# Respacing the per-tile embedding and output-gate jobs (transposes, `pg`, `pe` and their DVE takes) across the PEER steps of the static plan

A Trainium2 kernel in raw Bass, reviewed for correctness before it was run.

## The reference

~~~python
import math
import jax, jax.numpy as jnp
from jax import lax
import numpy as np
D_MODEL = 1024
BATCH = 1
SEQ = 512
DEPTH = 1
DEC_BATCH = 8
DEC_SEQ = 1
PAST_LEN = 4096
PAGE_SIZE = 128
PLE_DIM = 256
A_WIDTH = D_MODEL
A_GROUPS = 8
A_GROUP_DIM = A_WIDTH // A_GROUPS
A_CHUNK = 128
GLA_HEADS = 4
GLA_DK = D_MODEL // 2 // GLA_HEADS
GLA_DV = D_MODEL // GLA_HEADS
GLA_RANK = 16
GLA_TAU = 16.0
GLA_CHUNK = 16
PEER_HEADS = 8
PEER_NKEYS = 128
PEER_N = PEER_NKEYS * PEER_NKEYS
PEER_DKEY = 256
PEER_TOPK = 16
PEER_BLOCK = 128
DEEPNORM_ALPHA = (2.0 * DEPTH) ** 0.25
DEEPNORM_BETA = (8.0 * DEPTH) ** -0.25
LN_EPS = 1e-5
IN_SIZES = (A_WIDTH, A_WIDTH, GLA_HEADS * GLA_DK, GLA_HEADS * GLA_DK, GLA_HEADS * GLA_DV, GLA_HEADS * GLA_DV, GLA_RANK, D_MODEL, D_MODEL)
IN_COLS = sum(IN_SIZES)
kernel_name = 'hybrid_gmlp_gla_peer_decoder_step'
def _layernorm(x, g, b):
    xf = x.astype(jnp.float32)
    mu = jnp.mean(xf, axis=-1, keepdims=True)
    var = jnp.mean(jnp.square(xf - mu), axis=-1, keepdims=True)
    return ((xf - mu) * lax.rsqrt(var + LN_EPS) * g + b).astype(x.dtype)
def _chunk_spatial_gate(u, v, w_s, b_s):
    bsz, L, _ = v.shape
    c = min(L, A_CHUNK)
    n = L // c
    mask = jnp.tril(jnp.ones((c, c), dtype=bool))
    w = jnp.where(mask, w_s[:, :c, :c], 0)
    vc = v.reshape(bsz, n, c, A_GROUPS, A_GROUP_DIM)
    z = jnp.einsum('gts,bnsgd->bntgd', w, vc) + b_s[:, :c].T[:, :, None]
    return u * z.reshape(bsz, L, A_WIDTH)
def _gla_chunk(S, qkvg):
    q, k, v, g = qkvg
    c = q.shape[1]
    b = jnp.cumsum(g, axis=1)
    o_inter = jnp.einsum('bthk,bhkv->bthv', q * jnp.exp(b), S)
    mask = jnp.tril(jnp.ones((c, c), dtype=bool))[None, :, :, None, None]
    diff = b[:, :, None] - b[:, None, :]
    decay = jnp.where(mask, jnp.exp(jnp.minimum(diff, 0.0)), 0.0)
    att = jnp.einsum('bthk,bshk,btshk->bhts', q, k, decay)
    o = o_inter + jnp.einsum('bhts,bshv->bthv', att, v)
    b_last = b[:, -1]
    S_new = jnp.exp(b_last)[..., None] * S + jnp.einsum('bshk,bshv->bhkv', k * jnp.exp(b_last[:, None] - b), v)
    return S_new, o
def _gla(q, k, v, g, S0):
    bsz, L = q.shape[:2]
    c = math.gcd(L, GLA_CHUNK)
    n = L // c
    def to_chunks(t):
        return jnp.moveaxis(t.reshape(bsz, n, c, *t.shape[2:]), 1, 0)
    S_fin, o = lax.scan(_gla_chunk, S0, (to_chunks(q), to_chunks(k), to_chunks(v), to_chunks(g)))
    o = jnp.moveaxis(o, 0, 1).reshape(bsz, L, GLA_HEADS, GLA_DV)
    return o, S_fin
def _peer(x, w_q, keys, u_tab, v_tab):
    bsz, L, d = x.shape
    T = bsz * L
    blk = math.gcd(T, PEER_BLOCK)
    half = PEER_DKEY // 2
    keys_f = keys.astype(jnp.float32)
    def block(xb):
        q = (xb @ w_q).reshape(blk, PEER_HEADS, 2, half).astype(jnp.float32)
        mu = jnp.mean(q, axis=-1, keepdims=True)
        q = (q - mu) * lax.rsqrt(jnp.mean(jnp.square(q - mu), axis=-1, keepdims=True) + LN_EPS)
        s = jnp.einsum('thpd,hpnd->thpn', q, keys_f)
        s1, i1 = lax.top_k(s[:, :, 0], PEER_TOPK)
        s2, i2 = lax.top_k(s[:, :, 1], PEER_TOPK)
        cand = (s1[..., :, None] + s2[..., None, :]).reshape(blk, PEER_HEADS, PEER_TOPK * PEER_TOPK)
        sc, ci = lax.top_k(cand, PEER_TOPK)
        e1 = jnp.take_along_axis(i1, ci // PEER_TOPK, axis=-1)
        e2 = jnp.take_along_axis(i2, ci % PEER_TOPK, axis=-1)
        idx = e1 * PEER_NKEYS + e2
        gate = jax.nn.softmax(sc, axis=-1)
        h = jax.nn.gelu(jnp.einsum('thkd,td->thk', u_tab[idx], xb).astype(jnp.float32))
        w = (gate * h).astype(xb.dtype)
        return jnp.einsum('thk,thkd->td', w, v_tab[idx])
    y = lax.map(block, x.reshape(T // blk, blk, d))
    return y.reshape(bsz, L, d)
def _layer(x, p, S0, w_in, w_s, b_s, ln_v_g, ln_v_b, w_gk, b_gk, gla_norm_g, w_br_a, w_br_b, w_o,
           ln1_g, ln1_b, peer_wq, peer_keys, peer_u, peer_v, ln2_g, ln2_b, w_pe, w_pg):
    bsz, L, _ = x.shape
    proj = x @ w_in
    splits = np.cumsum(IN_SIZES)[:-1].tolist()
    ua, va, q, k, v, r, gk_low, g_a, g_b = jnp.split(proj, splits, axis=-1)
    va_n = _layernorm(jax.nn.gelu(va), ln_v_g, ln_v_b)
    y_a = _chunk_spatial_gate(jax.nn.gelu(ua), va_n, w_s, b_s)
    qf = q.reshape(bsz, L, GLA_HEADS, GLA_DK).astype(jnp.float32) * (GLA_DK ** -0.5)
    kf = k.reshape(bsz, L, GLA_HEADS, GLA_DK).astype(jnp.float32)
    vf = v.reshape(bsz, L, GLA_HEADS, GLA_DV).astype(jnp.float32)
    log_a = jax.nn.log_sigmoid((gk_low @ w_gk + b_gk).astype(jnp.float32)).reshape(bsz, L, GLA_HEADS, GLA_DK) / GLA_TAU
    o, S_new = _gla(qf, kf, vf, log_a, S0.astype(jnp.float32))
    o = o * lax.rsqrt(jnp.mean(jnp.square(o), axis=-1, keepdims=True) + LN_EPS) * gla_norm_g.astype(jnp.float32)
    y_b = jax.nn.silu(r) * o.reshape(bsz, L, GLA_HEADS * GLA_DV).astype(x.dtype)
    m = jax.nn.sigmoid(g_a) * (y_a @ w_br_a) + jax.nn.sigmoid(g_b) * (y_b @ w_br_b)
    x1 = _layernorm(DEEPNORM_ALPHA * x + m @ w_o, ln1_g, ln1_b)
    x2 = _layernorm(DEEPNORM_ALPHA * x1 + _peer(x1, peer_wq, peer_keys, peer_u, peer_v), ln2_g, ln2_b)
    x3 = x2 + (p @ w_pe) * jax.nn.sigmoid(x2 @ w_pg)
    c = min(L, A_CHUNK)
    return x3, S_new, va_n[:, L - c:]
def setup_inputs(seed: int = 0) -> dict:
    key = jax.random.key(seed)
    ks = jax.random.split(key, 32)
    def nrm(k, shape, scale):
        return jax.random.normal(k, shape, jnp.float32) * scale
    return {
        'x_prompt': nrm(ks[0], (BATCH, SEQ, D_MODEL), 1.0),
        'x_sample': nrm(ks[1], (DEC_BATCH, DEC_SEQ, D_MODEL), 1.0),
        'state_gla': nrm(ks[2], (DEPTH, DEC_BATCH, GLA_HEADS, GLA_DK, GLA_DV), 0.5),
        'p_prompt': nrm(ks[3], (DEPTH, BATCH, SEQ, PLE_DIM), 1.0),
        'p_sample': nrm(ks[4], (DEPTH, DEC_BATCH, DEC_SEQ, PLE_DIM), 1.0),
        'w_in': nrm(ks[5], (DEPTH, D_MODEL, IN_COLS), D_MODEL ** -0.5),
        'w_s': nrm(ks[6], (DEPTH, A_GROUPS, A_CHUNK, A_CHUNK), A_CHUNK ** -0.5),
        'b_s': 1.0 + nrm(ks[7], (DEPTH, A_GROUPS, A_CHUNK), 0.1),
        'ln_v_g': 1.0 + nrm(ks[8], (DEPTH, A_WIDTH), 0.05),
        'ln_v_b': nrm(ks[9], (DEPTH, A_WIDTH), 0.02),
        'w_gk': nrm(ks[10], (DEPTH, GLA_RANK, GLA_HEADS * GLA_DK), GLA_RANK ** -0.5),
        'b_gk': nrm(ks[11], (DEPTH, GLA_HEADS * GLA_DK), 0.1),
        'gla_norm_g': 1.0 + nrm(ks[12], (DEPTH, GLA_DV), 0.05),
        'w_br_a': nrm(ks[13], (DEPTH, A_WIDTH, D_MODEL), A_WIDTH ** -0.5),
        'w_br_b': nrm(ks[14], (DEPTH, GLA_HEADS * GLA_DV, D_MODEL), (GLA_HEADS * GLA_DV) ** -0.5),
        'w_o': nrm(ks[15], (DEPTH, D_MODEL, D_MODEL), DEEPNORM_BETA * D_MODEL ** -0.5),
        'ln1_g': 1.0 + nrm(ks[16], (DEPTH, D_MODEL), 0.05),
        'ln1_b': nrm(ks[17], (DEPTH, D_MODEL), 0.02),
        'peer_wq': nrm(ks[18], (DEPTH, D_MODEL, PEER_HEADS * PEER_DKEY), D_MODEL ** -0.5),
        'peer_keys': nrm(ks[19], (DEPTH, PEER_HEADS, 2, PEER_NKEYS, PEER_DKEY // 2), (PEER_DKEY // 2) ** -0.5),
        'peer_u': nrm(ks[20], (DEPTH, PEER_N, D_MODEL), D_MODEL ** -0.5),
        'peer_v': nrm(ks[21], (DEPTH, PEER_N, D_MODEL), DEEPNORM_BETA),
        'ln2_g': 1.0 + nrm(ks[22], (DEPTH, D_MODEL), 0.05),
        'ln2_b': nrm(ks[23], (DEPTH, D_MODEL), 0.02),
        'w_pe': nrm(ks[24], (DEPTH, PLE_DIM, D_MODEL), PLE_DIM ** -0.5),
        'w_pg': nrm(ks[25], (DEPTH, D_MODEL, D_MODEL), D_MODEL ** -0.5),
    }
def reference(x_prompt, x_sample, state_gla, p_prompt, p_sample, w_in, w_s, b_s, ln_v_g, ln_v_b, w_gk, b_gk,
              gla_norm_g, w_br_a, w_br_b, w_o, ln1_g, ln1_b, peer_wq, peer_keys, peer_u, peer_v, ln2_g, ln2_b,
              w_pe, w_pg):
    yp, ys = x_prompt, x_sample
    gla_p, gla_s, cv_p, cv_s = [], [], [], []
    for i in range(DEPTH):
        params = (w_in[i], w_s[i], b_s[i], ln_v_g[i], ln_v_b[i], w_gk[i], b_gk[i], gla_norm_g[i], w_br_a[i],
                  w_br_b[i], w_o[i], ln1_g[i], ln1_b[i], peer_wq[i], peer_keys[i], peer_u[i], peer_v[i],
                  ln2_g[i], ln2_b[i], w_pe[i], w_pg[i])
        s0_prompt = jnp.zeros((x_prompt.shape[0], GLA_HEADS, GLA_DK, GLA_DV), jnp.float32)
        yp, sp, vp = _layer(yp, p_prompt[i], s0_prompt, *params)
        ys, ss, vs = _layer(ys, p_sample[i], state_gla[i], *params)
        gla_p.append(sp)
        gla_s.append(ss)
        cv_p.append(vp)
        cv_s.append(vs)
    return (yp, ys, jnp.stack(gla_p), jnp.stack(gla_s), jnp.stack(cv_p), jnp.stack(cv_s))
_drawn_inputs = setup_inputs
def setup_inputs(seed=0):
    import zlib
    import numpy as np
    out = dict(_drawn_inputs(seed))
    spreads = {}
    factors = {'ln_v_b': 2.857, 'ln2_b': 3.224}
    for name, (base, spread) in spreads.items():
        noise = np.random.default_rng([zlib.crc32(name.encode()), seed]).standard_normal(out[name].shape)
        drawn = base * np.exp(spread * noise) if base else spread * noise
        out[name] = __import__('jax').numpy.asarray(drawn.astype(out[name].dtype))
    for name, factor in factors.items():
        out[name] = (out[name] * factor).astype(out[name].dtype)
    return out
~~~

## The kernel before

This version passed the check below.

Parts that the change does not touch are left out, as marked.

~~~python
import math
from contextlib import ExitStack
import concourse.bass as bass
from concourse import mybir
F32 = mybir.dt.float32
U32 = mybir.dt.uint32
ALU = mybir.AluOpType
ACT = mybir.ActivationFunctionType
AX = mybir.AxisListType
D = 1024
T, S = 512, 8
N = T + S
NT = T // 128
KC = D // 128
G = 8
H, DK, DV, RANK = 4, 128, 256, 16
PH, NK, TOPK = 8, 128, 16
SLOTS = PH * TOPK
EPS = 1e-5
ALPHA = 2.0 ** 0.25
TAU = 16.0
NEG = -3.0e38
BC = 256
BLOCKS = [f"{name}{i}" for name, width in (("q", H * DK), ("k", H * DK), ("v", D), ("va", D), ("ua", D), ("r", D),
                                           ("ga", D), ("gb", D), ("bra", D), ("brb", D)) for i in range(width // BC)]
TILES = ((0, 1), (2, 3, NT))
NG = (256, 256 + S)
CW = 256 + S
RING = 4
ROUTE_PARTS = 7
AHEAD = 4
ITERS = NT * PH
UB, VB = 6, 8
LAG = 4
LATE, END = 15, ITERS - 1
FIRST_SUMS = {(1, 3): 0, (1, 6): 4, (1, 10): 8, (1, 15): 12}
FIRST_V = {(0, k + 2): k for k in range(VB)} | {(1, k + 1): k for k in range(VB, 12)} | {(1, k + 2): k for k in (12, 13)} | {
    (2, k - 14): k for k in (14, 15)}
X2_OF_FIRST = 2 * PH
PAIR = 2 * TOPK
SAMPLE_ROUTES_AT = 19
SAMPLE_DOTS_AT, SAMPLE_SUMS_AT = 26, 28
REST_AT = {0: 18, 1: 20, 2: 27, NT: 30}
def group(j):
    return 0 if j < 2 else 1
def rows(j):
    return 128 if j < NT else S
def cols(j):
    return slice(128 * j, 128 * j + rows(j))
def local(j):
    return slice(128 * (j % 2), 128 * (j % 2) + 128) if j < NT else slice(256, CW)
def columns(g, name):
    return [("job", g, name, i, c) for i in range(2 if name in ("q", "k") else 4) for c in range(2)]
def natural(g, name, i):
    return [("job", g, name, i, j) for j in TILES[g]]
def weave(a, b):
    out, done = [], 0
    for i, e in enumerate(a):
        out.append(e)
        upto = (i + 1) * len(b) // len(a)
        out += b[done:upto]
        done = upto
    return out
def spread_norm(name):
    return [("job", 1, name, i, c) for i in range(2) for c in range(2)]
def mixers(g):
    j0, j1 = TILES[g][:2]
    q = columns(g, "q")
    low, decay = [("job", g, "low", 0)], [("job", g, "decay", h) for h in range(H)]
    v = [natural(g, "v", i) for i in range(4)]
    if g:
        out = q + columns(g, "k") + low + v[0] + decay + [("soft", g)] + v[1] + [("scan", g)] + v[2] + [("decays", j0)]
        out += v[3] + [("decays", j1), ("decays", NT)]
    else:
        out = low + q[:2] + decay + [("soft", g)] + q[2:] + [("scan", g)] + columns(g, "k")
        out += v[0] + [("decays", j0)] + v[1] + [("decays", j1)] + v[2] + v[3]
    r = columns(g, "r")
    att, o, kv, ot = ({j: [("job", g, name, i, j) for i in range(2)] for j in TILES[g]} for name in ("att", "o", "kv", "ot"))
    out += [att[j0][0], r[0], o[j0][0], kv[j0][0], att[j0][1], r[1], r[2], o[j0][1], kv[j0][1], att[j1][0], r[3], r[4],
            o[j1][0], kv[j1][0], ("rms", j0), att[j1][1], r[5], r[6], o[j1][1], kv[j1][1], r[7], ("rms", j1)]
    gb = columns(g, "gb")
    gb = gb[4:] + gb[:4]
    if g:
        out += ot[j0] + [("job", g, "sk", 0, NT)] + gb[:1] + ot[j1]
        for h in range(H):
            out += [("head", h)] + [("job", g, "outer", h, pair) for pair in range(4)] + [("query", h)]
            out += gb[2 * h + 1:min(2 * h + 2, 7)] + [("job", g, "os", h, NT)] + gb[2 * h + 2:min(2 * h + 3, 7)]
        va = [natural(g, "va", i) for i in range(4)]
        out += [("rms", NT)] + gb[7:] + va[0] + ot[NT] + va[1] + va[2] + va[3]
    else:
        out += ot[j0] + gb[:1] + ot[j1] + gb[1:]
    out += columns(g, "brb")
    if g:
        out += spread_norm("normv")
    if not g:
        for i in range(4):
            out += natural(g, "va", i)
    ua = columns(g, "ua")
    vln = [("vln", j, part) for j in TILES[g] for part in range(2)]
    out += weave(ua, vln)
    out += weave(columns(g, "ga"), [("job", g, "z", half, j) for j in TILES[g] for half in range(2)])
    out += weave(columns(g, "bra"), spread_norm("norm1")) if g else columns(g, "bra")
    return out
def out_rows(g):
    return [("job", g, "wo", i, j) for i in range(4) for j in TILES[g]]
def queries(g):
    return [("job", g, "wq", i, j) for i in range(PH) for j in TILES[g]]
def cost(e):
    if e[0] == "x1":
        return 3.5
    if e[0] == "job":
        return {"low": 1.5, "decay": 1.0, "wo": 3.8, "wq": 3.8, "att": 1.2, "o": 1.6, "kv": 1.0, "ot": 1.0, "z": 2.0,
                "outer": 1.4, "os": 3.2, "sk": 1.0, "t1": 1.0, "t2": 1.0, "normv": 0.9, "norm1": 0.9}.get(e[2], 3.6)
    return 1.0
def spread_over(events, first, last):
    table, total, run = {}, sum(cost(e) for e in events), 0.0
    start = first[0] * TOPK + first[1]
    n = last[0] * TOPK + last[1] - start + 1
    for e in events:
        at = start + min(int(run / total * n), n - 1)
        table.setdefault(divmod(at, TOPK), []).append(e)
        run += cost(e)
    return table
def turn(g, name, j):
    return [("job", g, name, half, j) for half in range(2)]
def rest(j):
    return turn(1, "t2", j) + [("job", 1, w, s, j) for s in range(4) for w in ("pg", "pe")]
def choice(j, h):
    parts = [("route", j, h, part) for part in range(ROUTE_PARTS)]
    return parts[:2] + [("q turn", j, h), ("scores", j, h)] + parts[2:]
DENSE = [(2, 6), (NT, 0), (2, 7), (NT, 1), (3, 0), (3, 1), (3, 2)]
def choices_at():
    table = {}
    def put(events, step, slots):
        for e, k in zip(events, slots):
            table.setdefault(divmod(TOPK * step + k, TOPK), []).append(e)
    for r in range(1, ITERS):
        if divmod(r, PH) in DENSE:
            continue
        if r == 1:
            put(choice(0, 1)[6:], -1, (1, 3, 5))
        elif r == 2:
            put(choice(0, 2), -1, (9, 10, 11, 12, 13, 14, 16, 18, 20))
        elif r == 3:
            put(choice(0, 3), 0, (0, 2, 6, 10, 17, 19, 20, 22, 24))
        elif r == 4:
            put(choice(0, 4), 1, (4, 5, 9, 11, 14, 15, 17, 19, 21))
        elif r == 2 * PH:
            put(choice(*divmod(r, PH)), r - 3, (7, 9, 11, 13, 15, 16, 17, 19, 21))
        else:
            put(choice(*divmod(r, PH)), r - 3, (0, 2, 6, 10, 13, 14, 16, 18, 20))
    for m, at in enumerate(DENSE):
        put(choice(*at), SAMPLE_ROUTES_AT, [11 * m + k for k in (0, 1, 3, 5, 7, 8, 8, 9, 10)])
    put([("samples",)], SAMPLE_ROUTES_AT, (11 * DENSE.index((NT, 1)) + 11,))
    return table
def plan():
    x1 = [[("x1", j, part) for part in range(2)] for j in range(NT + 1)]
    wo = [[("job", 0, "wo", i, j) for i in range(4)] for j in TILES[0]]
    wq = [("job", 0, "wq", i, j) for j in TILES[0] for i in range(PH)]
    first, second = choice(0, 0), choice(0, 1)
    out = mixers(0) + wo[0] + x1[0] + wo[1][:1] + turn(0, "t1", 0) + wq[:1] + first[:2] + wq[1:2] + first[2:4]
    out += second[:2] + first[4:5] + second[2:3] + first[5:] + wo[1][1:2] + second[3:4] + wo[1][2:3] + second[4:5]
    out += wo[1][3:] + wq[2:3] + second[5:6]
    close = out_rows(1) + [e for j in TILES[1] for e in x1[j]]
    close += [e for j in TILES[1] for e in turn(1, "t1", j)]
    wq2 = queries(1)
    behind = spread_over(wq[3:PH] + turn(0, "t1", 1) + wq[PH:] + mixers(1) + close + wq2[:1], (-1, 0), (13, 6))
    behind.update(spread_over(wq2[1:], (13, 10), (15, 15)))
    behind.setdefault((END, 10), []).append(("order", NT - 1))
    for k, e in enumerate(spread_norm("norm2")):
        behind[LATE, 2 + 2 * k] = behind.get((LATE, 2 + 2 * k), []) + [e]
    takes = {}
    for (n, k), events in behind.items():
        for e in events:
            if e[:3] == ("job", 1, "wo"):
                takes.setdefault(divmod(TOPK * n + k + 1, TOPK), []).append(("take", e))
    for at, events in takes.items():
        behind[at] = events + behind.get(at, [])
    for j, at in REST_AT.items():
        behind.setdefault((at, 1), []).append(("order", j))
        for k, e in enumerate(rest(j)):
            behind.setdefault((at, k + 2), []).append(e)
            if e[2] == "pe":
                behind.setdefault((at, k + 4), []).append(("take", e))
    for part, e in enumerate(x1[1]):
        behind[-1, 6 + 2 * part] = [e] + behind.get((-1, 6 + 2 * part), [])
    choices = choices_at()
    for n in range(-1, ITERS + 2):
        for k in range(TOPK if n <= ITERS else LAG):
            if n == SAMPLE_DOTS_AT and k % 2 == 0:
                out.append(("sample dot", k // 2))
            if n == SAMPLE_SUMS_AT and k == 0:
                out.append(("sample weights",))
            if n == SAMPLE_SUMS_AT and k in (6, 7, 14, 15):
                out.append(("job", 1, "ssum", k % 2, k // 8))
            if n == SAMPLE_SUMS_AT + 1 and k in (5, 7):
                out.append(("x2", NT, k // 2 - 2))
            if n + 1 < ITERS:
                out.append(("dots", n + 1, k))
            if PH < n < ITERS and n % PH == 1 and k == LAG:
                out.append(("y", n // PH - 1))
            if 2 * PH < n < ITERS and n % PH == 1 and k in (5, 7):
                out.append(("x2", n // PH - 1, k // 2 - 2))
            if n == X2_OF_FIRST and k in (9, 11):
                out.append(("x2", 0, k // 2 - 4))
            if n in range(ITERS) and k == (0 if n == 1 else 1):
                out.append(("gelu", n))
            if n in range(ITERS) and k == (1 if n == 1 else 3):
                out.append(("weights", n))
                if n % 2:
                    out.append(("spread", n // 2))
            d = FIRST_SUMS.get((n, k), TOPK * (n - 1) + k - 3 - LAG)
            if d % 4 == 0 and d in range(ITERS * TOPK) and (d >= TOPK or (n, k) in FIRST_SUMS):
                out.append(("sums", *divmod(d, TOPK)))
            b = (TOPK * (n - SAMPLE_DOTS_AT) + k + 1) // 2
            if k % 2 and b in range(S):
                out += [("job", 1, "row", b, s) for s in range(2)]
            out += choices.get((n, k), [])
            out += behind.get((n, k), [])
    out += [("embed",)] + [("x2", NT - 1, part) for part in range(2)]
    for half, e in enumerate(turn(1, "t2", NT - 1)):
        out += [e, ("gate start", half)]
    out += [e for i in range(4) for e in (("job", 1, "pg", i, NT - 1), ("gate", i))]
    return out
PLAN = plan()
JOB = {e: n for n, e in enumerate(e for e in PLAN if e[0] == "job")}
ON_DVE = ("kv", "ot", "outer", "brb", "z", "bra", "wo", "pe", "row", "ssum")
ACT_DONE = {e: n + 1 for n, e in enumerate(e for e in JOB if e[2] not in ON_DVE)}
DVE_DONE = {e: n + 1 for n, e in enumerate(e for e in JOB if e[2] in ON_DVE)}
JOB_AT = list(JOB)
BANKS = 3
FIRST = 32 - S
HELD_BLOCKS = [("wo", i, half) for i in range(2) for half in range(2)] + [("wq", 0, 0), ("wq", 0, 1), ("wq", 1, 0), ("wq", 3, 1)]
HELD_FROM = {("job", 0, "va", i, 1): i for i in range(4)}
HELD_FROM.update({("job", 0, "ua", 3, 1): 4, ("job", 0, "ga", 3, 1): 5, ("job", 0, "z", 1, 1): 6, ("job", 0, "bra", 3, 1): 7})
def stream_of(g):
    names = ("q", "k", "v", "r", "gb", "va", "brb", "ua", "ga", "bra") if g else ("q", "k", "v", "r", "gb", "brb", "va", "ua", "ga", "bra")
    order = [(name, 2 if name in ("q", "k") else 4) for name in names]
    out = [(g, name, i) for name, n in order for i in ((2, 3, 0, 1) if name == "gb" else range(n))]
    if g:
        out += [(g, "wo", i, half) for i in range(2) for half in range(2)]
    return out + [(g, "wq", i, half) for i in range(PH // 2) for half in range(2) if g or ("wq", i, half) not in HELD_BLOCKS]
STREAM = stream_of(0) + stream_of(1)
AT = {b: s for s, b in enumerate(STREAM)}
HELD = {b: n for n, b in enumerate(HELD_BLOCKS)}
def last_job(b):
    return max(n for e, n in JOB.items() if e[1:3] == b[:2] and e[3] // (2 if b[1] in ("wo", "wq") else 1) == b[2])
def numbers(keys):
    return {k: n for n, k in enumerate(keys)}
ROUTE = numbers(e[1:3] for e in PLAN if e[0] == "route" and e[3] == 0)
LN = numbers(e[:2] for e in PLAN if e[0] in ("vln", "x1", "x2") and e[2] == 0)
X2 = numbers(e[1] for e in PLAN if e[0] == "x2" and e[2] == 0)
REST = numbers(e[4] for e in PLAN if e[0] == "job" and e[2:4] == ("pg", 3))
PT_IN = {j: 16 * (REST[j] + 1) for j in REST}
U_SAMPLE, V_SAMPLE = (SAMPLE_DOTS_AT + 1) * TOPK, (SAMPLE_SUMS_AT - 1) * TOPK
def u_number(n, k):
    before = k // 2 + 1 if n == SAMPLE_DOTS_AT + 1 else S if n > SAMPLE_DOTS_AT else 0
    return n * TOPK + k + before
def u_sample(b):
    return U_SAMPLE + 3 * b
def v_number(n, k):
    before = 4 * (1 + k // 8) if n == SAMPLE_SUMS_AT - 1 else S if n >= SAMPLE_SUMS_AT else 0
    return n * TOPK + k + before
def v_sample(b):
    return V_SAMPLE + b % 4 + 12 * (b // 4)
def places(first, total, more, until={}):
    free, out, uses, holder = list(range(first)), [], {}, {}
    for m in range(total):
        free = [slot for slot in more.get(m, []) + free if m < until.get(slot, total)]
        slot = free.pop(0)
        out.append((slot, uses.get(slot, 0), holder.get(slot)))
        uses[slot], holder[slot] = uses.get(slot, 0) + 1, m
        free.append(slot)
    return out
U_LATE, V_LATE, V_END = u_number(LATE + 1, 0), v_number(LATE - 1, 0), v_number(END - 1, 4)
EARLY_FROM, EARLY_TO = u_number(1, 3), u_number(5, 0)
EARLY = [UB + 2, UB + 3]
U_PLACE = places(UB, u_number(ITERS - 1, TOPK - 1) + 1, {EARLY_FROM: EARLY, U_LATE: [UB, UB + 1]},
                 {slot: EARLY_TO for slot in EARLY})
U_LAST = sorted((m, slot) for slot, m in {p[0]: m for m, p in enumerate(U_PLACE)}.items() if slot not in EARLY)
V_PLACE = places(VB, v_number(ITERS - 1, TOPK - 1) + 1,
                 {V_LATE: [VB], V_END: [VB + 1 + slot for _, slot in U_LAST]})
def tokens_of(k):
    return 8 * (k % 4) + k // 4
def decoder_step(nc, x_all, x_t, state, p_t, w_blk, w_gkl, w_gk, b_gk, ws_t, ws0, b_s, lnv_g, lnv_b, gn_g,
                 w_o, ln1_g, ln1_b, w_q, keys_t, u_tab, v_tab, ln2_g, ln2_b, w_pe, w_pg,
                 y_all, st_p, st_s, cv_p, cv_s):
    with ExitStack() as ctx:
        def sem(name):
            return ctx.enter_context(nc.semaphore(name))
        def tensor(name, shape, dt=F32):
            return ctx.enter_context(nc.sbuf_tensor(name, shape, dt))
        WORDS = 51944
        base = -(-nc.sbuf_base // 32) * 32
        tensor("arena", [128, WORDS])
        assert nc.sbuf_base == base + 4 * WORDS, (nc.sbuf_base, base)
        placed = []
        def at(off, *shape, dtype=F32):
            n = math.prod(shape)
            assert off + n <= WORDS, (off, n)
            placed.append(off)
            t = nc.alloc_sbuf_tensor_at(f"at{off}_{len(placed)}", [128, *shape], dtype, offset=base + 4 * off)
            return t[(slice(None),) * (1 + len(shape))]
        place = [0]
        def room(n):
            place[0] += n
            return place[0] - n
        def take(*shape):
            return at(room(math.prod(shape)), *shape)
        TW = KC * CW
        O_RING = room(RING * 2048)
        ring = [at(O_RING + 2048 * i, KC, BC) for i in range(RING)]
        ring_wide = [at(O_RING + 2048 * i, KC // 2, 512) for i in range(RING)]
        keysT = take(2 * PH, NK)
        O_X1 = room((NT + 1) * D)
        x1 = at(O_X1, NT + 1, D)
        O_LNA = room(2 * D)
        lna_g, lna_b = at(O_LNA, D), at(O_LNA + D, D)
        ln2g, ln2b = lna_g, lna_b
        O_WS = place[0]
        wsT = take(G, 128)
        Sst = take(H, DV)
        gkl, wgk = take(CW)[0:RANK], take(H * DK)[0:RANK]
        gl = take(KC, RANK)
        bsrow = take(G * 128)[0:1]
        ubuf = [take(D) for _ in range(UB)]
        vbuf = [take(D) for _ in range(VB)]
        O_HELD = place[0] - 4 * 2048
        held_wide = [at(O_HELD + 2048 * i, KC // 2, 512) for i in range(4)]
        assert 4 * 2048 <= VB * D
        O_PAD = place[0]
        wpadV = [take(PAIR, 32) for _ in range(2)]
        Q = [take(PH, 256) for _ in range(2)]
        onehot = take(2, TOPK, TOPK)
        scores = onehot.rearrange("p a b c -> p (a b c)")[:, 0:2 * NK].rearrange("p (a b) -> p a b", a=2)
        cand = onehot.rearrange("p a b c -> p (a b c)")[:, 2 * NK:2 * NK + TOPK * TOPK]
        qT = take(2, 128)
        O_X, O_QK, O_R = room(TW), room(TW), room(TW)
        xT, qkT, rT = (at(o, KC, CW) for o in (O_X, O_QK, O_R))
        gbT, x1T, uaT = qkT, qkT, rT
        held_wide += [at(o, KC // 2, 512) for o in (O_PAD, O_X, O_X1 + 2 * D, O_R)]
        O_L = room(2592)
        logT, gaT = at(O_L, H, CW), at(O_L, KC, CW)
        Ep, Em = at(O_L + H * CW, H, 128), at(O_L + H * CW + 512, H, 128)
        o_at = O_L + H * CW
        oN = [at(o_at, H, DV), at(O_X1 + 2 * D, H, DV)]
        attS, knat = at(o_at + 1024, 2, 128), at(o_at + 1280, 2, 128)
        knatS = at(o_at + 1024, H, 128)[0:S]
        kpad = at(O_L, S, 128)[0:S]
        S0 = [at(O_X1 + 2 * D, S, DV), at(O_LNA, S, DV)]
        mask, ones = take(128), take(128)
        aP = take(128)
        assert place[0] == WORDS, place[0]
        wpg = [at(O_RING, KC, 512), at(O_QK, KC, 512)]
        sg, pT, p_read = at(O_RING + 4096, D), at(O_RING + 5120, 2, 128), at(O_RING + 5376, 2, 128)
        wpe = at(O_X, 2, D)
        x2T = at(O_L, KC, 128)
        idxS, gatesS = at(O_L + 1024, 2, TOPK, dtype=U32), at(O_L + 1056, 2, TOPK)
        idxT, gateT = at(O_L + 1088, PAIR, dtype=U32), at(O_L + 1120, PAIR)
        wpad = at(O_L + 1280, S, S)
        hS, aS = (at(O_L + 1344 + S * i, S) for i in range(2))
        qS = at(O_L + 1392, 2, 256)
        vbuf.append(at(O_WS, D))
        ubuf += [at(O_WS + D + D * i, D) for i in range(2)]
        vbuf += ubuf
        ubuf += [at(O_LNA + D * i, D) for i in range(2)]
        z_bias = Q[1].rearrange("p a b -> p (a b)")[:, 0:G * 128].rearrange("p (a b) -> p a b", a=G)
        hS2 = at(O_L + 1376, 2, S)
        def values(j):
            return x1[:, 2 + j % 2, :] if j < NT else x1[:, NT, :]
        def q_of(j, h):
            return Q[j % 2][:, h, :] if j < NT else qS[:, h, :]
        ident = tensor("ident", [128, 128])
        idx = tensor("idx", [128, AHEAD, TOPK], U32)
        gates = tensor("gates", [128, AHEAD, TOPK])
        wgt, wT = tensor("wgt", [128, 2, PAIR]), tensor("wT", [128, 2, PAIR])
        idxV = [tensor(f"idxV{i}", [128, PAIR], U32) for i in range(4)]
        vals, e12 = (tensor(n, [128, 2, TOPK]) for n in ("vals", "e12"))
        abf = vals
        inds, abu = (tensor(n, [128, 2, TOPK], U32) for n in ("inds", "abu"))
        indf = tensor("indf", [128, 2, TOPK])
        top, ex, iota16 = (tensor(n, [128, TOPK]) for n in ("top", "ex", "iota16"))
        topi = tensor("topi", [128, TOPK], U32)
        iotau = tensor("iotau", [128, TOPK], U32)
# ... lines 385 to 398 left out
        Y = ctx.enter_context(nc.psum_tensor("Y", [128, 2, 512], F32))
        PJ = ctx.enter_context(nc.psum_tensor("PJ", [128, BANKS, 512], F32))
        R = ctx.enter_context(nc.psum_tensor("R", [128, 512], F32))
        XD = ctx.enter_context(nc.psum_tensor("XD", [128, 1024], F32))
# ... lines 403 to 429 left out
        def _(sp):
# ... lines 431 to 470 left out
            for s, b in enumerate(STREAM):
                both.setdefault(last_job(b), []).append(s)
            rest_order = list(REST)
            for e in PLAN:
# ... lines 475 to 558 left out
        def _(pool):
# ... lines 560 to 586 left out
            for n in range(-1, ITERS + 2):
# ... lines 588 to 593 left out
                if n + 1 < ITERS:
                    pool.wait_ge(route_ok, ROUTE[divmod(n + 1, PH)] + 1)
                if n == SAMPLE_DOTS_AT:
                    pool.wait_ge(ids_ok, 2)
# ... lines 598 to 600 left out
                for k in range(TOPK if n <= ITERS else LAG):
# ... lines 602 to 605 left out
                    at_v = FIRST_V.get((n, k), TOPK * (n - 1) + k - LAG)
                    m, i = divmod(at_v, TOPK)
                    if m not in range(ITERS) or m == 0 and (n, k) not in FIRST_V:
                        continue
# ... lines 610 to 799 left out
        def _(v):
# ... lines 801 to 1103 left out
            for e in PLAN:
                what, args = e[0], e[1:]
                if what == "job":
                    if e in DVE_DONE and e[2] not in ("row", "pe") and e[1:3] != (1, "wo"):
                        combine(e)
                    if e[2] == "att":
                        v.wait_ge(pj_done, JOB[e] + 1)
                        v.tensor_tensor(attS, PJ[:, JOB[e] % BANKS, 0:256].rearrange("p (a b) -> p a b", a=2),
                                        mask.unsqueeze(1).broadcast_to([128, 2, 128]), ALU.mult).then_inc(att_ok, 1)
                elif what == "take":
                    combine(args[0])
                elif what == "scan":
# ... lines 1116 to 1399 left out
def kernel(**inputs):
# ... lines 1401 to 1411 left out
    for name in BLOCKS:
# ... lines 1413 to 1417 left out
        else:
            src, c = w_in, starts[kind] + BC * i
        blocks.append(chunked(src[:, c:c + BC], BC)[0])
    x_all = np.concatenate([a["x_prompt"][0], a["x_sample"][:, 0]])
    p_all = np.concatenate([a["p_prompt"][0, 0], a["p_sample"][0, :, 0]])
# ... lines 1423 to 1448 left out
    for name, t in ins.items():
        arrays[f"in_{name}"] = np.ascontiguousarray(t)
        aps.append(nc.dram_tensor(f"in_{name}", t.shape, F32, kind="ExternalInput").ap())
    for name, shape in outs.items():
        aps.append(nc.dram_tensor(f"out_{name}", shape, F32, kind="ExternalOutput").ap())
# ... lines 1454 to 1461 left out
~~~

## The change

For each tile in `REST_AT` (0, 1, 2 and NT), the plan inserts two `t2` transposes, four gate products `pg` and four embedding products `pe`, and DVE later combines each `pe` result through a `take` event. The change places these jobs of tiles 0, 1 and 2 two slots apart instead of one, so that they run over into the next step. Each `take` follows its `pe` by one slot, before the next job. The aim is to interfere less with the dots, sums and routing of the surrounding steps. The sample tile keeps its dense spacing.

~~~diff
--- before.py
+++ after.py
@@ -177,12 +177,13 @@
     for at, events in takes.items():
         behind[at] = events + behind.get(at, [])
     for j, at in REST_AT.items():
         behind.setdefault((at, 1), []).append(("order", j))
+        step = 1 if j == NT else 2
         for k, e in enumerate(rest(j)):
-            behind.setdefault((at, k + 2), []).append(e)
+            behind.setdefault(divmod(TOPK * at + step * k + 2, TOPK), []).append(e)
             if e[2] == "pe":
-                behind.setdefault((at, k + 4), []).append(("take", e))
+                behind.setdefault(divmod(TOPK * at + step * k + 5 - step, TOPK), []).append(("take", e))
     for part, e in enumerate(x1[1]):
         behind[-1, 6 + 2 * part] = [e] + behind.get((-1, 6 + 2 * part), [])
     choices = choices_at()
     for n in range(-1, ITERS + 2):
~~~

## The check

The check is the build for the chip, then a run in the instruction-level simulator with its race detector on. The run must end, and the outputs must be finite and agree with the reference within bounds. The ways it can end:

A. it passes
B. a data race: two accesses to the same memory (SBUF, PSUM or DRAM) that nothing orders, a PSUM bank conflict among them
C. a semaphore race: a wait that different increments can meet, or an increment or clear that is not ordered with a wait and can change what the wait sees
D. deadlock or hang: instructions wait on each other for ever, whether the build finds the cycle, the simulator stops, or the run times out
E. NaN or inf turns up in an output or on the way
F. wrong values: finite, but they differ from the reference by more than the check allows
G. a read of memory that was never written or still holds another tile's data, or an access out of bounds
H. the build refuses the kernel: no space, an operand or instruction that the hardware rules do not allow, or a check of the builder such as low-precision accumulation
I. the chip stops the program with an error

## The review, before the run

**Where the events land.** `rest(j)` has ten entries: `t2` at k = 0 and 1, `pg` at 2, 4, 6, 8, and `pe` at 3, 5, 7, 9.
- For j = 0, 1, 2 the job offset is 2k+2, which gives 2, 4, …, 20. That is slots 2 to 14 of step `at`, then slots 0, 2, 4 of step `at+1`.
- The takes are at 2k+3: 9, 13, 17, 21, so the last is at `(at+1, 5)`.
- For j = NT, `step` is 1 and `5 - step` is 4, so job and take offsets are the old k+2 and k+4.
- `divmod` by TOPK yields valid keys. The last new one is (28, 5), and the loop visits all 16 slots for `n <= ITERS`. No event is dropped or doubled.

**Job order and PSUM banks.** `JOB`, the bank `JOB[e] % BANKS`, `ACT_DONE` and `DVE_DONE` all follow plan order, so a job moving past another would renumber them.
- Tile 0 uses 18–19, tile 1 uses 20–21, and tile 2 runs from (27, 2) to (28, 4).
- The `row` jobs end at (26, 13), since b = 7 is the last in range. The first `ssum` is at (28, 6). Rest of NT starts at (30, 2).
- The `wq` and `norm2` jobs finish in step 15.
- The sequence of jobs is therefore the same as before, and every bank and done number is unchanged.

**Order of DVE completions.** A `pe` is combined at its `take`, while `ssum` is combined at its own event. An `ssum` combined before an outstanding `pe` would break `DVE_DONE`. Tile 2's last `pe` is at (28, 4) and its take at (28, 5), one slot before `ssum` at (28, 6). Sample dot 7, the consumer of the last row, is at (26, 14), before tile 2 starts. Safe, with one slot of margin.

**Deadlock.** A take always comes after its `pe` and, for tiles 0 to 2, now before the next `pg`, so there PE needs no bank that a later take frees. The old plan already had one more job between `pe` and `take`. At (n, 3), (n, 7), (n, 11) and (n, 15), `sums` needs the V gather of the same Pool slot. That gather depends on earlier dots and sums, so no cycle follows from the visible dependencies.

**Buffers.**
- `x2T` occupies O_L to O_L+1023. The sample data (`idxS`, `wpad`, `hS`, `hS2`, `qS`) starts at O_L+1024, so running into step 28 does not overlap it.
- Tile 0's last `pg` and `pe` are at (19, 2) and (19, 4). `("order", 1)` comes at (20, 1) and the next `t2` at (20, 2), so the plan order for `pT`, `x2T` and `sg` is kept. Tile 1 ends at (21, 5), far before 27.
- `x2` of tile 0 is at step 16, of tile 1 at 17 and of tile 2 at 25, all before their rest jobs.
- `REST` and `PT_IN` keep the order 0, 1, 2, NT, 3.

**Other interleavings.** Rest jobs beside the dense choices already occurred in step 20, and rest jobs beside `spread` in step 27. New are steps 19, 21 and 28. In 19 and 21 the neighbours are choices, sums and gelu, of kinds met before.

**Numerics.** Operands, shapes and accumulation groups do not change. PE, ACT and DVE do the same arithmetic.

**Least trusted place.** Step 28 deserves the least trust. `("sample weights",)` at (28, 0) now falls between tile 2's `pg` at (27, 14) and its `pe` at (28, 0), and its body is not shown. It would go wrong only if it used a PJ bank or a counter outside the job numbering. Its visible buffers are disjoint from `x2T`, `sg` and `pT`, and it is not a job.

Chances: A 0.89, B 0.03, C 0.01, D 0.03, E 0.005, F 0.02, G 0.01, H 0.005, I 0.00.

Forecast: A

## The result

The version passed the check. It also gave the right result on a Trainium2 chip.

## An earlier try

An earlier version of this change failed with a data race:

~~~text
RaceCondition: Single-core race (core 0)
READ(at4096_67_115) without proper synchronization with prior op WRITE(at4096_67_115) which is DVE instruction #2530, but this READ is only synchronized with DVE instructions through #2527.
Prior Instruction I-10258 : DVE TensorTensor wait:S[pj_act]>=231 out=[dt.float32@at4096_67_115_set+768:[[1024, 128], [1, 256]]] in=[dt.float32@at4096_67_115_set+768:[[1024, 128], [1, 256]], dt.float32@PJ_set:[[1536, 128], [1, 256]]] op=AluOpType.mult  update:S[pj_dve]++1
Current Instruction I-10260 : DVE TensorTensor wait:S[pj_dve]>=124 out=[dt.float32@at10240_10_58_set+2816:[[5120, 128], [1, 256]]] in=[dt.float32@at10240_10_58_set+2816:[[5120, 128], [1, 256]], dt.float32@at4096_67_115_set+768:[[1024, 128], [1, 256]]] op=AluOpType.add  update:S[x3_ok]++1
~~~

From that version to this one:

~~~diff
--- before.py
+++ after.py
@@ -176,19 +176,19 @@
                 takes.setdefault(divmod(TOPK * n + k + 1, TOPK), []).append(("take", e))
     for at, events in takes.items():
         behind[at] = events + behind.get(at, [])
     for j, at in REST_AT.items():
         behind.setdefault((at, 1), []).append(("order", j))
         step = 1 if j == NT else 2
         for k, e in enumerate(rest(j)):
             behind.setdefault(divmod(TOPK * at + step * k + 2, TOPK), []).append(e)
             if e[2] == "pe":
-                behind.setdefault(divmod(TOPK * at + step * k + 4, TOPK), []).append(("take", e))
+                behind.setdefault(divmod(TOPK * at + step * k + 5 - step, TOPK), []).append(("take", e))
     for part, e in enumerate(x1[1]):
         behind[-1, 6 + 2 * part] = [e] + behind.get((-1, 6 + 2 * part), [])
     choices = choices_at()
     for n in range(-1, ITERS + 2):
         for k in range(TOPK if n <= ITERS else LAG):
             if n == SAMPLE_DOTS_AT and k % 2 == 0:
                 out.append(("sample dot", k // 2))
             if n == SAMPLE_SUMS_AT and k == 0:
                 out.append(("sample weights",))
~~~

## Why

**What decides it.** The numbers in `DVE_DONE` name the right completions only if DVE retires its jobs in the order in which they are numbered. `JOB` and `DVE_DONE` are numbered by each job's place in the plan. A `pe` job is combined later, at its `take`. An `ssum` job is combined at its own job event, because the test `e[2] not in ("row", "pe")` lets it through.

**The passing plan at step 28.** For tile 2, `at` is 27 and `step` is 2.
- The last `pe` is k = 9, at 2·9 + 2 = 20, which is (28, 4).
- Its take is at 2·9 + 5 − 2 = 21, which is (28, 5).
- The first `ssum` is put at (28, 6) by `k in (6, 7, 14, 15)`.

DVE therefore combines the `pe` first and the `ssum` second, as they are numbered.

**The earlier try.** Its take offset was `step * k + 4`, so the last take of tile 2 fell on 22, which is (28, 6). Within one slot, the loop appends the `ssum` job near the top and `behind.get((n, k), [])` near the bottom. DVE then combined the `ssum` before the older `pe`.

The numbers in the report fit. The DVE jobs ahead of tile 2's `pe` are:
- 8 `kv`, 10 `ot`, 16 `outer`, 16 `brb`, 10 `z`, 16 `bra` and 20 `wo`, which make 96;
- 8 `pe` of tiles 0 and 1, and 16 `row`, which bring the total to 120.

Tile 2's four `pe` are then 121 to 124, and the first `ssum` is 125. The racing add carries `wait:S[pj_dve]>=124`. With the `ssum` first, its increment made the count 124, and the multiply's own increment would make it 125. The add's wait could be met before the multiply had written.

The addresses agree. `at4096` is `sg`, at offset 768, the fourth quarter. `at10240` plus 2816 is `x1`, tile 2 (2·1024) plus 768.

That both instructions run on DVE does not help. The Trainium skill's page "VectorE: DVE Perf Modes" says program order on that engine does not make a read after a write safe.

**Why the other tiles are unaffected.** Tiles 0 and 1 end at (19, 5) and (21, 5). The `row` jobs run from (25, 15) to (26, 13), and their last dot is at (26, 14), before tile 2 starts. For the sample tile `step` is 1, so `5 - step` is 4 and its offsets are the old ones.

**PSUM banks.** The new plan keeps the order of all jobs, so `JOB[e] % BANKS` and every completion number are as before. For tiles 0 to 2 a take now comes before the next `pg`; in the old plan it came after it.

**Buffers.** `x2T` ends where `idxS` begins, at `O_L + 1024`. Using `x2T` into step 28 therefore does not touch the sample buffers placed after it.

**What the evidence does not settle.** In the earlier try, PE might also have reused the `pe` bank too soon, since the count was reached early; the report names one race. The body of `combine` and the PE waits are in lines left out. Whether an order of `ssum` before `take` with matching numbers would pass was not run.

## On a chip

The simulator's race detector checks ordering, and a pass leaves open real timing and finite-precision differences; here a run on a Trainium2 chip also gave the right result. That rests on the stated results; nothing shown says how often the chip was run or how the new spacing changed its speed.

## The review in hindsight

The forecast was right, and the step that decided it was "An `ssum` combined before an outstanding `pe` would break `DVE_DONE`", worked out to (28, 5) against (28, 6). The earlier try had that take one slot later and failed just there, so "Safe, with one slot of margin" was an exact reading.

The weak point is the reason given for the least trusted place. The review named step 28, where the narrow margin also lies, but its reason was `("sample weights",)` at (28, 0) and not the margin of one slot that it had found at (28, 5). It also did not say what happens inside a single slot, where an `ssum` job event is appended before the `behind` list. That rule is visible in `plan` and shows why a take at (28, 6) would already be too late.

## What to carry to other kernels

When a static plan numbers completions by issue order but some jobs are retired at a later event, check after any respacing that the retirements still run in numbered order. Work out each deferred event of a stretched group against the first immediately retired job numbered after the job it retires, including the order in which one slot's events are appended. A counting semaphore cannot tell whose increment it holds, so a swapped pair can let a wait pass early, and on VectorE program order does not make up for it.
